# A change to a kernel

A Trainium2 kernel in Tile. Each change is traced through the code before it is run; then its result is given, and at the end why.

## The inputs

From the reference program:

~~~python
D_MODEL = 2048
BATCH = 1
SEQ = 128
DEPTH = 1
DEC_BATCH = 1
DEC_SEQ = 512
PAST_LEN = 128
GRID_W = 64
N_HEADS = 8
QK_NOPE_DIM = 128
ROPE_DIM = 64
V_DIM = 128
KV_RANK = 256
ATTN_W = N_HEADS * V_DIM
CONV_W = D_MODEL - ATTN_W
CONV_K = 3
Q_COLS = N_HEADS * (QK_NOPE_DIM + ROPE_DIM)
IN_COLS = Q_COLS + KV_RANK + ROPE_DIM + 3 * CONV_W
D_FF = -(-8 * D_MODEL // (3 * 256)) * 256
Q_BLOCK = 128
ROPE_THETA = 10000.0
EPS = 1e-6
kernel_name = "hybrid_mla_shortconv_diffusion_step"
_drawn_inputs = setup_inputs
def setup_inputs(seed: int = 0) -> dict:
    key = jax.random.key(seed)
    ks = jax.random.split(key, 24)
    f32 = jnp.float32
    def nrm(k, shape, s=1.0):
        return jax.random.normal(k, shape, f32) * s
    def gain(k, shape):
        return 1.0 + 0.05 * jax.random.normal(k, shape, f32)
    return {
        'x_prompt': nrm(ks[0], (BATCH, SEQ, D_MODEL)),
        'x_sample': nrm(ks[1], (DEC_BATCH, DEC_SEQ, D_MODEL)),
        'cache_ckv': nrm(ks[2], (DEC_BATCH, DEPTH, PAST_LEN, KV_RANK)),
        'cache_krope': nrm(ks[3], (DEC_BATCH, DEPTH, PAST_LEN, ROPE_DIM)),
        'c': nrm(ks[4], (DEC_BATCH, D_MODEL)),
        'c_ctx': nrm(ks[5], (D_MODEL,)),
        'w_ada': nrm(ks[6], (DEPTH, D_MODEL, 6 * D_MODEL), 0.5 * D_MODEL ** -0.5),
        'b_ada': nrm(ks[7], (DEPTH, 6 * D_MODEL), 0.02),
        'g_norm1': gain(ks[8], (DEPTH, D_MODEL)),
        'w_in': nrm(ks[9], (DEPTH, D_MODEL, IN_COLS), D_MODEL ** -0.5),
        'g_kv': gain(ks[10], (DEPTH, KV_RANK)),
        'w_uk': nrm(ks[11], (DEPTH, KV_RANK, N_HEADS, QK_NOPE_DIM), KV_RANK ** -0.5),
        'w_uv': nrm(ks[12], (DEPTH, KV_RANK, N_HEADS, V_DIM), KV_RANK ** -0.5),
        'w_conv': nrm(ks[13], (DEPTH, CONV_K, CONV_W), CONV_K ** -0.5),
        'g_attn_out': gain(ks[14], (DEPTH, ATTN_W)),
        'g_conv_out': gain(ks[15], (DEPTH, CONV_W)),
        'w_out': nrm(ks[16], (DEPTH, D_MODEL, D_MODEL), D_MODEL ** -0.5),
        'g_norm2': gain(ks[17], (DEPTH, D_MODEL)),
        'w_gate_up': nrm(ks[18], (DEPTH, D_MODEL, 2 * D_FF), D_MODEL ** -0.5),
        'w_down': nrm(ks[19], (DEPTH, D_FF, D_MODEL), D_FF ** -0.5),
        'g_final': gain(ks[20], (D_MODEL,)),
    }
def setup_inputs(seed=0):
    import zlib
    import numpy as np
    out = dict(_drawn_inputs(seed))
    spreads = {}
    factors = {'cache_krope': 3.351, 'g_attn_out': 5.654, 'g_conv_out': 5.62, 'g_norm2': 4.099}
    for name, (base, spread) in spreads.items():
        noise = np.random.default_rng([zlib.crc32(name.encode()), seed]).standard_normal(out[name].shape)
        drawn = base * np.exp(spread * noise) if base else spread * noise
        out[name] = __import__('jax').numpy.asarray(drawn.astype(out[name].dtype))
    for name, factor in factors.items():
        out[name] = (out[name] * factor).astype(out[name].dtype)
    return out
~~~

## The kernel

This version passes the check below. Parts that the changes do not touch are left out, as marked.

~~~python
from contextlib import ExitStack
import numpy as np
import concourse.bacc as bacc
import concourse.bass as bass
import concourse.tile as tile
from concourse import mybir
from concourse.bass_utils import run_bass_kernel_spmd
F32 = mybir.dt.float32
F32R = mybir.dt.float32r
AF = mybir.ActivationFunctionType
ALU = mybir.AluOpType
AX = mybir.AxisListType
P = 128
D = 2048
KT = D // P
NH = 8
NOPE = 128
ROPE = 64
KVR = 256
CW = 1024
# ... lines 21 to 37 stand in the diff
    n = 0
    for name, w in names:
        _OFF[name] = (n, n + w)
        n += w
    return n
NFIRST = _columns(("bada1", 2 * 32), ("g1", 2 * KT), ("gkv", 2), ("ctx", 2 * P), ("ctxkr", P), ("sel", 4))
NCONST = _columns(("bada2", 2 * 64), ("g2", 2 * KT), ("gattn", 8), ("gconv", 8), ("gfin", KT), ("wconv", 24), ("ident", P))
# ... lines 45 to 65 stand in the diff
        return tagged(name, shape, bufs)
    def psA():
        return psum.tile([P, 2, 512], F32, name="psA", tag="psA", bufs=2)
    def psB():
        return psum.tile([P, 512], F32, name="psB", tag="psB", bufs=4)
    def sam(t):
        return t[:, :, 0:256]
    def pro(t):
        return t[:, :, 256:320]
    def row(t):
        return t[:, :, 0:320]
    def two(ap, n):
        return ap.rearrange("p (j n) -> p j n", j=2)
    PARTS = ((0, sam), (1, pro))
    def last_of(engine):
        return next(i for i in reversed(nc.cur_bb.bb.instructions) if i.engine == engine.engine)
    class after:
        def __init__(self, *ins):
            self.c = [tc.issue_after(i) for i in ins]
        def __enter__(self):
            for c in self.c:
                c.__enter__()
        def __exit__(self, *e):
            for c in self.c:
                c.__exit__(*e)
    def split(hi, lo, src):
        A.copy(hi, src)
        return V.tensor_tensor(lo, src, hi.bitcast(F32), op=ALU.subtract)
    def split_mul(hi, lo, src, s):
# ... lines 95 to 107 stand in the diff
            for j in halves:
                newest[T] = T.matmul(out[:, j, 0:n], w[p], x[q][:, j, 0:n], start=first and i == 0, stop=last and i == 2).ins
    def fetch(dst, src):
        with after(newest[nc.sync]):
            newest[nc.sync] = nc.sync.dma_start(dst, src).ins
    newest = {}
    cc = pool.tile([P, KT, 2], F32, name="cc")
    newest[nc.sync] = nc.sync.dma_start(cc, a["cc"]).ins
    const = pool.tile([P, NCONST], F32, name="const")
    const1 = R(F32, (P, NFIRST))
    def cst(name, *dims):
        lo, hi = _OFF[name]
        ap = (const1 if name in ("bada1", "g1", "gkv", "ctx", "ctxkr", "sel") else const)[:, lo:hi]
        if len(dims) == 2:
            ap = ap.rearrange("p (a b) -> p a b", a=dims[0])
        return ap
    ident = cst("ident")
    bada = cst("bada2", 64, 2)
    ones = pool.tile([P, P], F32, name="ones")
    G.memset(ones, 1.0)
    eps = pool.tile([P, 1], F32, name="eps")
    G.memset(eps, EPS)
    sc = pool.tile([P, KT, 2], F32, name="sc")
# ... lines 131 to 135 left out
    mod2 = pool.tile([P, 64, 2], F32, name="mod2")
    def rstd(ssq, width, halves=(0, 1), out=None, wide=False):
# ... lines 138 to 140 left out
        ps = {j: pa[:, j, 0:320] if wide else psB()[:, 0:320] for j in halves}
        for j in halves:
            T.matmul(ps[j], ones, ssq[:, j, :], start=True, stop=True)
        for j in halves:
            A.activation(t[:, j, :], ps[j], AF.Ln, bias=eps, scale=1.0 / width)
            V.tensor_scalar(v[:, j, :], ps[j], 1.0 / width, EPS, op0=ALU.mult, op1=ALU.add)
        hs = slice(halves[0], halves[-1] + 1)
        vv, tt, oo = v[:, hs, :], t[:, hs, :], out[:, hs, :]
        A.activation(oo, tt, AF.Exp, scale=-0.5)
        V.tensor_tensor(tt, oo, oo, op=ALU.mult)
        V.scalar_tensor_tensor(tt, tt, -0.5, vv, op0=ALU.mult, op1=ALU.mult)
        V.scalar_tensor_tensor(oo, tt, 1.5, oo, op0=ALU.add, op1=ALU.mult)
        return out
    def add_sq(acc, t, first, e=G):
        if first:
            A.activation(acc, t, AF.Square)
        else:
            q = T2()
            qv = q if len(t.shape) == 3 else q[:, 0, :]
            A.activation(qv, t, AF.Square)
            e.tensor_tensor(acc, acc, qv, op=ALU.add)
    def ada1(g):
# ... lines 163 to 173 stand in the diff
                for j in range(4):
                    T.matmul(pb[32 * j:32 * j + 32, 0:P], scp[:, 4 * q + 2 * i + j // 2, :],
                             ws[i][:, j // 2, (j % 2) * P:(j % 2 + 1) * P], start=q + i == 0, stop=q + i == 4)
        if g == 0:
            fetch(const1, a["const1"])
        ev = small([P, 256], "ev", 1)
        A.copy(ev[:, 0:P], pb[:, 0:P])
        T.matmul(pb[:, 256:260], ev[:, 0:P], cst("sel"), start=True, stop=True)
        b = cst("bada1").rearrange("p (s k v) -> p k s v", s=2, v=2)[:, g]
# ... lines 183 to 200 stand in the diff
        yield
        with after(newest[T]):
            pb = psB()
            for v in range(2):
                for j in range(4):
                    T.matmul(pb[32 * j:32 * j + 32, v * P:(v + 1) * P], ones[:, 0:32], acc[v][:, j * P:(j + 1) * P],
                             start=True, stop=True)
            ev = small([P, 256], "ev", 1)
            A.copy(ev, pb[:, 0:256])
        yield
        with after(newest[T]):
            for v in range(2):
                T.transpose(pb[:, 256 + v * P:256 + (v + 1) * P], ev[:, v * P:(v + 1) * P], ident)
            col = pb[:, 256:512].rearrange("p (v j x) -> p j v x", v=2, j=4)[:, :, :, 0]
            fs = slice(4 * b, 4 * b + 4)
            V.tensor_tensor(mod2[:, fs, :], col, bada[:, 4 * b:4 * b + 4, :], op=ALU.add)
            if 8 <= b < 12:
                g = cst("g2", KT, 2)[:, 4 * (b - 8):4 * (b - 8) + 4, :]
                V.scalar_tensor_tensor(mod2[:, fs, :], mod2[:, fs, :], 1.0, g, op0=ALU.add, op1=ALU.mult)
    def ada2_steps():
        prev = iter(())
        for b in (0, 1, 2, 3, 4, 8, 5, 9, 6, 10, 7, 11, 12, 13, 14, 15):
            gen = ada2(b)
            for _ in range(16):
                next(gen)
                next(prev, None)
                yield b
            prev = gen
        for _ in prev:
# ... lines 230 to 237 stand in the diff
    def rest_of_background():
        for _ in steps:
            pass
    def modulate(xk, sh, sc_):
        hi, lo = R(F32R, (P, 2, 322)), R(F32R, (P, 2, 322))
        for v, f in PARTS:
            split_mul(f(hi), f(lo), f(xk), sc_[:, v:v + 1])
# ... lines 245 to 258 stand in the diff
        o = R() if out is None else None
        for v, f in PARTS:
            A.activation(f(o) if out is None else out[v], f(t), AF.Identity, bias=c2[:, v:v + 1])
        return o
    hs = []
    part = [None] * NEARLY
    ssq = R()
    for k in GROUPS[0]:
        ada1(k)
    for gi, ks in enumerate(GROUPS):
        ws = {}
# ... lines 270 to 288 stand in the diff
            else:
                V.tensor_tensor(part[m], ps[:, :, 0:322], part[m], op=ALU.add)
    r1 = rstd(ssq, D)
    nc.sync.dma_start(const, a["const"])
    cos, sin = R(F32, (P, 2, 256)), R(F32, (P, 2, 256))
    nc.sync.dma_start(cos, a["rope"][0])
    nc.sync.dma_start(sin, a["rope"][1])
    def rope(p):
        o, t = R(), T2(F32, (P, 2, 256))
        V.tensor_tensor(sam(o), sam(p), cos, op=ALU.mult)
        for q in range(4):
            i, o_ = 32 * q, 32 * (q ^ 1)
            V.tensor_tensor(t[o_:o_ + 32], sam(p)[i:i + 32], sin[i:i + 32], op=ALU.mult)
        V.tensor_tensor(sam(o), sam(o), t, op=ALU.add)
# ... lines 303 to 311 stand in the diff
        q = R()
        add_sq(q, ps[0], True)
        add_sq(q, ps[1], False, V)
        rk = rstd(q, KVR)
        ctx = cst("ctx", 2, P)
        for i in range(2):
            n = T1()
            V.scalar_tensor_tensor(n, ps[i], cst("gkv")[:, i:i + 1], rk, op0=ALU.mult, op1=ALU.mult)
            split(ckv_h[i][:, 0:128], ckv_l[i][:, 0:128], ctx[:, i, :])
            split(two(ckv_h[i][:, 128:640], 256), two(ckv_l[i][:, 128:640], 256), sam(n))
            A.copy(two(ckvp[:, i, :], 64), pro(n))
        nc.scalar.dma_start(a["o_ckv"], ckvp)
    def early_kr():
        ko = rope(finish(part[2], r1))
        split(kr_h[:, 0:128], kr_l[:, 0:128], cst("ctxkr"))
        split(two(kr_h[:, 128:640], 256), two(kr_l[:, 128:640], 256), sam(ko))
        for i in range(2):
            G.memset(krp[i], 0.0)
            A.copy(two(krp[i][64 * i:64 * i + 64, :], 64), pro(ko)[64 * i:64 * i + 64])
        nc.scalar.dma_start(a["o_kr"], krp[0][0:64, :])
    def early_qr():
        qr.append(rope(finish(part[3 + len(qr)], r1)))
    def early_qn():
        qn.append(finish(part[7], r1))
# ... lines 336 to 354 stand in the diff
        finish(proj(a["w_rest"][3 * c], hs, n=322), r1, seq(z))
        t, c2 = scaled(proj(a["w_rest"][3 * c + 1], hs, n=322), r1)
        for v, f in PARTS:
            V.scalar_tensor_tensor(seq(z)[v], f(t), c2[:, v:v + 1], seq(z)[v], op0=ALU.add, op1=ALU.mult)
        A.mul(y, z, wcv[:, c, 1:2])
        for lo, hi in ((0, S), (S, 640)):
            V.scalar_tensor_tensor(y[:, lo + 1:hi], z[:, lo:hi - 1], wcv[:, c, 0:1], y[:, lo + 1:hi],
                                   op0=ALU.mult, op1=ALU.add)
            V.scalar_tensor_tensor(y[:, lo:hi - 1], z[:, lo + 1:hi], wcv[:, c, 2:3], y[:, lo:hi - 1],
                                   op0=ALU.mult, op1=ALU.add)
# ... lines 365 to 371 stand in the diff
    for h in range(1, NH):
        qn.append(finish(proj(a["w_rest"][23 + h], hs, n=322), r1))
    del hs
# ... lines 375 to 381 stand in the diff
            for r in range(2):
                mm3(ps, [t[:, r, cs] for t in uk], (two(ckv_h[r], 320), two(ckv_l[r], 320)), r == 0, r == 1)
            kh, kl = R(F32R), R(F32R)
            split(kh, kl, row(ps))
# ... lines 386 to 392 stand in the diff
        for t0 in (0, 2, 4):
            n = min(2, 5 - t0)
            pb = psB()
            pv = pb.rearrange("p (t e d) -> p t e d", t=2, e=2)
            for t in range(t0, t0 + n):
                out = pb[:, (t - t0) * 256:(t - t0 + 1) * 256]
                ts = slice(t * P, (t + 1) * P)
                for r in range(2):
                    T.matmul(out, ckv_h[r][:, ts], uv[0][:, r, :], start=r == 0, stop=False)
                    T.matmul(out, ckv_h[r][:, ts], uv[1][:, r, :], start=False, stop=False)
                    T.matmul(out, ckv_l[r][:, ts], uv[0][:, r, :], start=False, stop=r == 1)
            for e in range(2):
                split(vh[e][:, t0:t0 + n, :], vl[e][:, t0:t0 + n, :], pv[:, 0:n, e, :])
# ... lines 406 to 414 stand in the diff
        pr, e = h // 2, h % 2
        qh, ql, qs = R(F32R, (P, S)), R(F32R, (P, S)), R(F32R, (P, S))
        split_mul(two(qh, 256), two(ql, 256), sam(qn[h]), SCALE)
        a0, b0 = 64 * e, 64 * (1 - e)
        split_mul(two(qs[a0:a0 + 64, :], 256), two(qs[b0:b0 + 64, :], 256), sam(qr[pr])[a0:a0 + 64], SCALE)
        qp = small([P, C], "qnp")
        A.mul(two(qp, 64), pro(qn[h]), SCALE)
# ... lines 422 to 428 stand in the diff
        V.tensor_scalar(p, p, sm, None, op0=ALU.mult)
    attn = []
    assq = R()
    def scores(h, k, q, qrp, j):
        kh, kl, kp = k
        qh, ql, qs, qnp = q
        out = []
        for t in (2 * j, 2 * j + 1):
            ts = slice(t * P, (t + 1) * P)
            ps = psA()
# ... lines 439 to 445 stand in the diff
            pb = psB()
            T.matmul(pb[:, 0:C], qnp, kp, start=True, stop=False)
            T.matmul(pb[:, 0:C], qrp, krp[h % 2], start=False, stop=True)
            p = small([P, C], "pp")
            softmax(pb[:, 0:C], p)
            out.append(p)
        return out
    def values(h, v, j, p):
        vh, vl, vp = v
        if j == 0:
            attn.append(R())
        o = attn[h]
        po = psB()
        for k0 in (0, 2, 4):
            n = min(2, 5 - k0)
            pb = psB()
# ... lines 462 to 468 stand in the diff
                    T.matmul(po[:, 0:256], st[:, k0 + k, :], mv[:, k, :], start=k0 + k == 0 and i == 0,
                             stop=k0 + k == 4 and i == 2)
        A.copy(o[:, j, 0:256], po[:, 0:256])
        if j:
            pb = psB()
            T.transpose(pb[:, 0:C], p[2], ident)
            pt = small([P, C], "pt")
            A.copy(pt, pb[:, 0:C])
            T.matmul(pb[:, 256:256 + C], vp, pt, start=True, stop=True)
            A.copy(pro(o), two(pb[:, 256:256 + C], 64))
            add_sq(assq, o, h == 0)
    def gain(t, g):
        hl = R(F32R), R(F32R)
        split_mul(*hl, t, g)
        return hl
    credit[1] = RATES[1]
    kv = kv_pair(0)
    k = kv[0](0)
    with after(last_of(A), last_of(V)):
# ... lines 488 to 490 left out
    for h in range(NH):
        for j in range(2):
            p = scores(h, k, q, kv[2], j)
            todo.append((h, kv[1][h % 2], j, p))
            if len(todo) > LAG:
                values(*todo.pop(0))
            if h == 6 and j == 0:
                late = list(anchor)
# ... lines 499 to 504 left out
    while todo:
        values(*todo.pop(0))
    def add_gated(ps, r, m):
        t = T1()
        V.tensor_tensor(t, row(ps), r, op=ALU.mult)
        for v, f in PARTS:
            V.scalar_tensor_tensor(f(x1[m]), f(t), mod2[:, m, v:v + 1], f(x1[m]), op0=ALU.mult, op1=ALU.add)
    x1 = []
    credit[1] = RATES[2]
    na = []
# ... lines 515 to 521 stand in the diff
            nc.sync.dma_start(x1[m], a["x"][m])
            add_gated(ps, rc, m)
            if m >= 8:
                with after(last_of(A), last_of(V)):
                    na.append(gain(attn.pop(0), cst("gattn")[:, m - 8:m - 7]))
            if m == 12:
# ... lines 528 to 619 stand in the diff
        col = ps[:, n:n + c]
        for i in range(c):
            T.matmul(col[:, i:i + 1], ssq[:, i * P:(i + 1) * P], ones[:, 0:1], start=True, stop=True)
        A.activation(t, col, AF.Sqrt, bias=eps, scale=1.0 / D)
        V.tensor_scalar(v, col, 1.0 / D, EPS, op0=ALU.mult, op1=ALU.add)
        V.reciprocal(y, t)
        V.tensor_tensor(t, y, y, op=ALU.mult)
        V.scalar_tensor_tensor(t, t, -0.5, v, op0=ALU.mult, op1=ALU.mult)
        V.scalar_tensor_tensor(y, t, 1.5, y, op0=ALU.add, op1=ALU.mult)
        for i in range(c):
# ... lines 630 to 636 stand in the diff
        nc.sync.dma_start(a["o_y"][:, ms[0]:ms[-1] + 1, off:off + n], o)
# ... lines 638 to 644 stand in the diff
                for i, (p, q) in enumerate(((0, 0), (0, 1), (1, 0))):
                    T.matmul(two(pb[:, 0:n], n // 2), ws[m][p][:, kk, :], mids[kk][q][:, :, c0:c1],
                             start=kk + i == 0, stop=kk == CHUNK - 1 and i == 2)
            newest[T] = last_of(T)
            for v, lo, hi in ((0, c0, min(c1, 256)), (1, 256, c1)):
                if lo < hi:
                    xo = x1[m][:, :, lo:hi]
                    V.scalar_tensor_tensor(xo, two(pb[:, 0:n], n // 2)[:, :, lo - c0:hi - c0], mod2[:, 48 + m, v:v + 1], xo,
                                           op0=ALU.mult, op1=ALU.add)
            sq = two(fssq if m == 0 else T2(F32, (P, n)), n // 2)
            A.activation(sq, x1[m][:, :, c0:c1], AF.Square)
            newest[V] = last_of(V)
            if m:
                e = V if m > KT - 3 else G
                e.tensor_tensor(two(fssq, n // 2), two(fssq, n // 2), sq, op=ALU.add)
            if off and m == 2:
                with after(newest[T]):
                    rf = rstd_tokens(last, 384)
            if off and 4 <= m < KT - 2:
                with after(newest[V]):
                    for i in range((m - 4) * KT // 10, (m - 3) * KT // 10):
                        out_y([i], slice(128, 320), 384, 0, rf)
        last = fssq
# ... lines 668 to 675 stand in the diff
    s = np.zeros((P, 4), np.float32)
    for j in range(4):
        for v in range(2):
            s[32 * j + v, 2 * (j % 2) + v] = 1.0
    return s
def _tables():
    rows = S // GRID_W
    row = np.repeat(np.arange(rows, dtype=np.float32), GRID_W)
    col = np.tile(np.arange(GRID_W, dtype=np.float32), rows)
    nf = ROPE // 4
    inv = np.float32(10000.0) ** (-np.arange(nf, dtype=np.float32) / np.float32(nf))
    ang = np.concatenate([row[:, None] * inv, col[:, None] * inv], axis=-1).astype(np.float32)
    cos, sin = np.cos(ang).T, np.sin(ang).T
    return np.ascontiguousarray(np.stack([np.concatenate([cos] * 4), np.concatenate([sin, -sin] * 2)])
                                .reshape(2, P, 2, 256).astype(np.float32))
def _arrays(i):
    i = {k: np.asarray(v) for k, v in i.items()}
    d = {}
    xs, xp = i["x_sample"][0], i["x_prompt"][0]
    x = np.concatenate([xs[:256], xp[:64], xs[256:], xp[64:]])
# ... lines 696 to 705 left out
    ], axis=1))
    d["const"] = np.ascontiguousarray(np.concatenate([
        bada[:, 64:], dup(i["g_norm2"][0]), _feat(i["g_attn_out"][0]), _feat(i["g_conv_out"][0]), _feat(i["g_final"]),
        i["w_conv"][0].T.reshape(8, P, 3).transpose(1, 0, 2).reshape(P, -1),
        np.eye(P, dtype=np.float32),
    ], axis=1))
    d["cc"] = np.ascontiguousarray(np.stack([_feat(i["c"][0]), _feat(i["c_ctx"])], axis=2))
    wa = i["w_ada"][0]
    d["ada1"] = np.ascontiguousarray(wa[:, :2 * D].reshape(4, 4, P, 2, KT, P).transpose(4, 0, 2, 1, 3, 5)
                                     .reshape(KT, 4, P, 4, 256))
    d["ada2"] = np.ascontiguousarray(wa[:, 2 * D:].reshape(8, 2, P, 16, 512).transpose(3, 0, 2, 1, 4))
# ... lines 717 to 720 left out
    heads = w[:, :o1].reshape(D, NH, QK)
    kr = w[:, o2:o3]
    early = np.concatenate([w[:, o1:o2], kr, kr, heads[:, :, NOPE:].reshape(D, -1), heads[:, :NEARLY - 7, :NOPE].reshape(D, -1)], axis=1)
    d["w_early"] = np.ascontiguousarray(early.reshape(KT, P, NEARLY, P))
    bg, cg, u = (w[:, o3 + n * CW:o3 + (n + 1) * CW].reshape(D, 8, P) for n in range(3))
    trip = np.stack([u, cg, bg], axis=2).reshape(D, -1)
    d["w_rest"] = _cols(np.concatenate([trip, heads[:, NEARLY - 7:, :NOPE].reshape(D, -1)], axis=1), 39 - NEARLY)
    uk, uv = i["w_uk"][0].reshape(2, P, 4, 256), i["w_uv"][0].reshape(2, P, 4, 256)
# ... lines 729 to 737 stand in the diff
def kernel(**inputs):
    arrays = _arrays(inputs)
    nc = bacc.Bacc("TRN2", target_bir_lowering=False, num_devices=1, dynamic_dma_scratch_size=1024)
    aps = {n: nc.dram_tensor(n, v.shape, F32, kind="ExternalInput").ap() for n, v in arrays.items()}
    for n, s in _OUTS.items():
        aps[n] = nc.dram_tensor(n, s, F32, kind="ExternalOutput").ap()
    build(nc, aps)
    res = run_bass_kernel_spmd(nc, [arrays], core_ids=[0]).results[0]
    y = res["o_y"].transpose(1, 0, 2).reshape(D, S + C)
    a, b = y[:, :384].reshape(D, 2, 192), y[:, 384:].reshape(D, 2, P)
    ys = np.ascontiguousarray(np.concatenate([b, a[:, :, :P]], axis=2).reshape(D, S).T)[None]
    yp = np.ascontiguousarray(a[:, :, P:].reshape(D, C).T)[None]
    ckv = np.ascontiguousarray(res["o_ckv"].transpose(2, 1, 0).reshape(C, KVR))[None, None]
    kr = np.ascontiguousarray(res["o_kr"].T)[None, None]
    return yp, ys, ckv, kr
~~~

## The check

Each version is built for the chip and then run in the instruction-level simulator with its race detector on. The run must end, and the outputs must be finite and agree with the reference within bounds. A version can fail by a data race, a semaphore race, a deadlock, NaN or inf, wrong values, a read of memory that it has not written, or a refusal by the build. The simulator fills memory that was never written with NaN and refuses most reads of bytes that still belong to an earlier tile. Tile gives a tile its slot at its first write; tiles of one tag take their slots in the order in which the code first writes them, while other ready work may be reordered; a deadlock over slots is found when the kernel is built. The race detector takes semaphore waits and drains, with what follows from them, as order. Queue order serves between TensorE's matmuls and transposes, except in the row-tile case below; on another engine it does not order a compute instruction's write after an earlier compute instruction's read, whatever the distance. It also counts as data races, when nothing orders them, two engines on one PSUM bank and 32-partition quadrant, reads included; two matmuls from different row tiles of one tiling mode into one bank and quadrant; and two Pool instructions in which different Q7 cores both read or both write the same 16 partitions, the cores being counted from each operand's start partition. A wait on an engine's compute instruction covers its earlier compute instructions. Most reads of SBUF or PSUM bytes last written under another tensor's name are refused, padding included.

## Change 1, to the kernel above

~~~diff
--- before.py
+++ after.py
@@ -21,17 +21,21 @@
 DFF = 5632
 NMID = DFF // P
 CHUNK = 4
-NCH = NMID // CHUNK
+NU = KT // 4
+ND_U = (NMID - CHUNK) // 4
+WINDOW = KT // 2
 S = 512
 C = 128
 QK = NOPE + ROPE
 SCALE = QK ** -0.5
 EPS = 1e-6
 GRID_W = 64
-NR, NT = 55, 6
+NR, NT, ND = 57, 3, 6
 NEARLY = 8
 GROUPS = [(0,), (1,)] + [(k, k + 1) for k in range(2, KT, 2)]
-RATES = (1.3, 0.0, 1.3, 0.5, 1.0)
+RATES = (1.22, 0.0, 1.22, 0.0, 0.25)
+PRODUCTS = (("p1", 0, "b11", 322), ("p2", 1, "b21", 322), ("p6", 5, "t2", 322), ("p7", 3, "t3", 322),
+            ("p4", 2, "t4", 322), ("p5", 4, "n1", 320), ("p3", 6, "b22", 320))
 LAG = 1
 _OFF = {}
 def _columns(*names):
@@ -45,21 +49,22 @@
 def build(nc, a):
     with tile.TileContext(nc, schedule_with_timeline_sim=True) as tc, ExitStack() as es:
         pool = es.enter_context(tc.tile_pool(name="sb", bufs=1))
-        psum = es.enter_context(tc.tile_pool(name="ps", bufs=1, space=bass.MemoryType.PSUM))
-        _emit(nc, tc, pool, psum, a)
-class _Halves:
-    def __init__(self, t0, t1):
-        self.t = (t0, t1)
-    def __getitem__(self, key):
-        return self.t[key[1]][key[0], key[2]]
-def _emit(nc, tc, pool, psum, a):
+        dram = es.enter_context(tc.tile_pool(name="dr", bufs=1, space=bass.MemoryType.DRAM))
+        _emit(nc, tc, pool, dram, a)
+def _emit(nc, tc, pool, dram, a):
     V, A, T, G = nc.vector, nc.scalar, nc.tensor, nc.gpsimd
+    psums = ExitStack()
+    psum = psums.enter_context(tc.tile_pool(name="ps", bufs=1, space=bass.MemoryType.PSUM, reuse_waits="tile"))
     def R(dtype=F32, shape=(P, 2, 320), name="r"):
         return pool.tile(list(shape), dtype, name=name, tag="R", bufs=NR)
     def T1(dtype=F32, shape=(P, 2, 320), name="t1"):
         return pool.tile(list(shape), dtype, name=name, tag="T1", bufs=NT)
     def T2(dtype=F32, shape=(P, 2, 320), name="t2"):
         return pool.tile(list(shape), dtype, name=name, tag="T2", bufs=NT)
+    def brief(n, name):
+        return pool.tile([P, n], F32, name=name, tag="D", bufs=ND)
+    def dr(name, shape):
+        return dram.tile(list(shape), F32, name=name, tag=name, bufs=1)
     def tagged(tag, shape, bufs, dtype=F32):
         return pool.tile(list(shape), dtype, name=tag, tag=tag, bufs=bufs)
     def small(shape, name, bufs=2):
@@ -95,13 +100,13 @@
         A.mul(hi, src, s)
         V.scalar_tensor_tensor(lo, src, s, hi.bitcast(F32), op0=ALU.mult, op1=ALU.subtract)
     def load(src, shape):
-        raw = tagged("wr", shape, 3)
+        raw = tagged("wr", shape, 2)
         nc.sync.dma_start(raw, src)
         return raw
     def wsplit(raw):
-        hi, lo = tagged("wh", raw.shape, 4, F32R), tagged("wl", raw.shape, 4, F32R)
+        hi, lo = tagged("wh", raw.shape, 2, F32R), tagged("wl", raw.shape, 2, F32R)
         newest[V] = split(hi, lo, raw).ins
-        background()
+        background(2)
         return hi, lo
     def mm3(out, w, x, first, last, n=320, halves=(0, 1)):
         for i, (p, q) in enumerate(((0, 0), (0, 1), (1, 0))):
@@ -163,11 +168,11 @@
         pb = psB()
         for q in range(4):
             if q % 2:
-                ws = [T2(F32, (P, 2, 256)) for _ in range(2)]
+                ws = [R(F32, (P, 2, 256)) for _ in range(2)]
                 for i in range(2):
                     fetch(ws[i], a["ada1"][g, q, :, 2 * i:2 * i + 2])
             else:
-                w = tagged("wr", (P, 4, 256), 3)
+                w = tagged("wr", (P, 4, 256), 2)
                 fetch(w, a["ada1"][g, q])
                 ws = [w[:, 0:2], w[:, 2:4]]
             for i in range(2):
@@ -183,18 +188,19 @@
         V.tensor_tensor(mod1[:, g], two(pb[:, 256:260], 2), b, op=ALU.add)
         V.scalar_tensor_tensor(mod1[:, g, 1], mod1[:, g, 1], 1.0, cst("g1", KT, 2)[:, g, :], op0=ALU.add, op1=ALU.mult)
     def ada2(b):
-        acc = [tagged("acc", (P, 512), 2) for _ in range(2)]
+        acc = [brief(512, "acc") for _ in range(2)]
         for q in range(8):
-            w = tagged("aw", (P, 2, 512), 2)
-            nc.sync.dma_start(w, a["ada2"][b, q])
+            ws = [brief(512, "aw") for _ in range(2)]
+            for kk in range(2):
+                nc.sync.dma_start(ws[kk], a["ada2"][b, q, :, kk])
             for kk in range(2):
                 k = 2 * q + kk
                 with after(newest[V]):
                     for v in range(2):
                         if k == 0:
-                            V.tensor_scalar(acc[v], w[:, kk], sc[:, k, v:v + 1], None, op0=ALU.mult)
+                            V.tensor_scalar(acc[v], ws[kk], sc[:, k, v:v + 1], None, op0=ALU.mult)
                         else:
-                            V.scalar_tensor_tensor(acc[v], w[:, kk], sc[:, k, v:v + 1], acc[v],
+                            V.scalar_tensor_tensor(acc[v], ws[kk], sc[:, k, v:v + 1], acc[v],
                                                    op0=ALU.mult, op1=ALU.add)
                 yield
         yield
@@ -230,8 +236,8 @@
             yield b
     steps = ada2_steps()
     credit = [0.0, 0.0]
-    def background():
-        credit[0] += credit[1]
+    def background(n):
+        credit[0] += n * credit[1]
         while credit[0] >= 1:
             credit[0] -= 1
             next(steps, None)
@@ -245,14 +251,9 @@
         split(hi[:, :, 320:322], lo[:, :, 320:322], sh.unsqueeze(2).broadcast_to([P, 2, 2]))
         return hi, lo
     def scaled(ps, r, out=None):
-        t, c2 = out or T1(), small([P, 2], "c2", 4)
-        if isinstance(ps, _Halves):
-            for j in range(2):
-                V.tensor_tensor(t[:, j, :], ps[:, j, 0:320], r[:, j, :], op=ALU.mult)
-                V.tensor_copy(c2[:, j:j + 1], ps[:, j, 320:321])
-        else:
-            V.tensor_tensor(t, row(ps), r, op=ALU.mult)
-            V.tensor_copy(c2, ps[:, :, 320])
+        t, c2 = out or T1(), small([P, 2], "c2", 3)
+        V.tensor_tensor(t, row(ps), r, op=ALU.mult)
+        V.tensor_copy(c2, ps[:, :, 320])
         return t, c2
     def finish(ps, r, out=None):
         t, c2 = scaled(ps, r)
@@ -270,19 +271,21 @@
         for k in ks:
             x = T1()
             fetch(x, a["x"][k])
-            raw = tagged("aw", (P, NEARLY, P), 2)
-            fetch(raw, a["w_early"][k])
+            raw = [R(F32, (P, 4, P)) for _ in range(2)]
+            for i in range(2):
+                fetch(raw[i], a["w_early"][k][:, 4 * i:4 * i + 4])
             hs.append(modulate(x, mod1[:, k, 0], mod1[:, k, 1]))
             add_sq(ssq, x, k == 0)
+            ws[k] = [tagged(n, (P, NEARLY, P), 2, F32R) for n in ("wh", "wl")]
             for i in range(2):
-                ws[k, i] = wsplit(raw[:, 4 * i:4 * i + 4, :])
+                newest[V] = split(*(t[:, 4 * i:4 * i + 4, :] for t in ws[k]), raw[i]).ins
         if gi + 1 < len(GROUPS):
             for k in GROUPS[gi + 1]:
                 ada1(k)
         for m in range(NEARLY):
             ps = psA()
             for k in ks:
-                mm3(ps, [t[:, m % 4, :] for t in ws[k, m // 4]], hs[k], k == ks[0], k == ks[-1], 322)
+                mm3(ps, [t[:, m, :] for t in ws[k]], hs[k], k == ks[0], k == ks[-1], 322)
             if gi == 0:
                 part[m] = R(F32, (P, 2, 322))
                 V.tensor_copy(part[m], ps[:, :, 0:322])
@@ -303,9 +306,10 @@
         A.copy(pro(o), pro(p))
         return o
     ckv_h, ckv_l = [R(F32R, (P, 640)) for _ in range(2)], [R(F32R, (P, 640)) for _ in range(2)]
-    ckvp = pool.tile([P, 2, C], F32, name="ckvp")
+    prompt = R(F32, (P, 4, C))
+    ckvp = prompt[:, 0:2, :]
     kr_h, kr_l = R(F32R, (P, 640)), R(F32R, (P, 640))
-    krp = [pool.tile([P, C], F32, name=f"krp{i}") for i in range(2)]
+    krp = [prompt[:, 2 + i, :] for i in range(2)]
     qr, qn = [], []
     def early_ckv():
         ps = [finish(part[i], r1) for i in range(2)]
@@ -336,19 +340,18 @@
     early = [early_ckv, early_kr, early_qr, early_qr, early_qr, early_qr, early_qn]
     def proj(w, xs, pieces=(0, 1), n=320):
         ps = psA()
-        for i in pieces:
-            raw = load(w[i], (P, 8, P))
-            for kk in range(8):
-                if kk % 4 == 0:
-                    ws = wsplit(raw[:, kk:kk + 4, :])
-                mm3(ps, [t[:, kk % 4, :] for t in ws], xs[8 * (i - pieces[0]) + kk], i == pieces[0] and kk == 0,
-                    i == pieces[-1] and kk == 7, n)
+        lo, hi = 8 * pieces[0], 8 * pieces[-1] + 8
+        raw = load(w[:, lo:hi], (P, hi - lo, P))
+        for k in range(hi - lo):
+            if k % 8 == 0:
+                ws = wsplit(raw[:, k:k + 8, :])
+            mm3(ps, [t[:, k % 8, :] for t in ws], xs[k], k == 0, k == hi - lo - 1, n)
         return ps
     def seq(t):
         return two(t[:, 0:S], 256), two(t[:, S:640], 64)
     credit[1] = RATES[0]
     wcv = cst("wconv", 8, 3)
-    conv = []
+    conv = [dr(f"conv{c}", (P, 640)) for c in range(8)]
     cssq = R()
     for c in range(8):
         z, y = T2(F32, (P, 640)), T2(F32, (P, 640))
@@ -365,7 +368,7 @@
         t, c2 = scaled(proj(a["w_rest"][3 * c + 2], hs, n=322), r1, R())
         for v, f in PARTS:
             V.scalar_tensor_tensor(f(t), f(t), c2[:, v:v + 1], seq(y)[v], op0=ALU.add, op1=ALU.mult)
-        conv.append(t)
+        nc.scalar.dma_start(two(conv[c], 320), t)
         if early:
             early.pop(0)()
         add_sq(cssq, t, c == 0)
@@ -375,7 +378,9 @@
     rc = rstd(cssq, CW, out=cssq)
     def kv_pair(pr):
         raw = load(a["w_kv"][pr], (P, 2, 2, 256))
-        uk, uv = wsplit(raw[:, 0]), wsplit(raw[:, 1])
+        both = wsplit(raw)
+        uk, uv = [t[:, 0] for t in both], [t[:, 1] for t in both]
+        pk = R(F32, (P, 5, C))
         def keys(e):
             cs = slice(e * P, (e + 1) * P)
             ps = psA()
@@ -386,7 +391,7 @@
             pb = psB()
             for r in range(2):
                 T.matmul(pb[:, 0:C], raw[:, 0, r, cs], ckvp[:, r, :], start=r == 0, stop=r == 1)
-            kp = small([P, C], "kp")
+            kp = pk[:, e, :]
             A.copy(kp, pb[:, 0:C])
             return kh, kl, kp
         vh, vl = [R(F32R, (P, 5, P)) for _ in range(2)], [R(F32R, (P, 5, P)) for _ in range(2)]
@@ -406,9 +411,9 @@
         pb = psB()
         for r in range(2):
             T.matmul(pb[:, 0:256], ckvp[:, r, :], raw[:, 1, r, :], start=r == 0, stop=r == 1)
-        vp = small([P, 256], "vp")
+        vp = pk[:, 2:4, :].rearrange("p a b -> p (a b)")
         A.copy(vp, pb[:, 0:256])
-        qp = small([P, C], "qrp")
+        qp = pk[:, 4, :]
         A.mul(two(qp, 64), pro(qr[pr]), SCALE)
         return keys, [(vh[e], vl[e], vp[:, e * P:(e + 1) * P]) for e in range(2)], qp
     def q_split(h):
@@ -422,7 +427,7 @@
         return qh, ql, qs, qp
     anchor = []
     def softmax(s, p):
-        nm, sm = small([P, 1], "nm", 4), small([P, 1], "sm", 4)
+        nm, sm = small([P, 1], "nm", 3), small([P, 1], "sm", 3)
         i = V.tensor_reduce(nm, s, axis=AX.XY if len(s.shape) == 3 else AX.X, op=ALU.max, negate=True)
         anchor[:] = [A.activation(p, s, AF.Exp, bias=nm, accum_out=sm).ins, i.ins]
         V.reciprocal(sm, sm)
@@ -439,7 +444,7 @@
             for i, (st, mv) in enumerate(((qh, kh), (qh, kl), (ql, kh), (qs, two(kr_h, 320)), (qs, two(kr_l, 320)))):
                 for i2 in range(2):
                     T.matmul(ps[:, i2, 0:320], st[:, ts], mv[:, i2, :], start=i == 0, stop=i == 4)
-            p = T1()
+            p = R()
             softmax(row(ps), p)
             out.append(p.rearrange("p a b -> p (a b)"))
         if j:
@@ -462,7 +467,7 @@
             for k in range(n):
                 for t in range(2):
                     T.transpose(pb[:, k * 256 + t * P:k * 256 + (t + 1) * P], p[t][:, (k0 + k) * P:(k0 + k + 1) * P], ident)
-            ph, pl = T2(F32R, (P, 2, 256)), T2(F32R, (P, 2, 256))
+            ph, pl = T1(F32R, (P, 2, 256)), T2(F32R, (P, 2, 256))
             split(ph[:, 0:n, :], pl[:, 0:n, :], two(pb, 256)[:, 0:n, :])
             for k in range(n):
                 for i, (st, mv) in enumerate(((vh, ph), (vh, pl), (vl, ph))):
@@ -515,7 +520,9 @@
     with after(*late):
         nv = []
         for k in range(8):
-            nv.append(gain(conv.pop(0), cst("gconv")[:, k:k + 1]))
+            t = R()
+            nc.sync.dma_start(t, two(conv[k], 320))
+            nv.append(gain(t, cst("gconv")[:, k:k + 1]))
         for m in range(KT):
             ps = proj(a["w_out"][m], nv, (0,))
             x1.append(R())
@@ -528,92 +535,160 @@
                 with after(newest[T]):
                     ra = rstd(assq, CW, out=assq)
     del nv
+    def splits(xs, n, wide):
+        (b1, b2), e = xs, G if wide else V
+        ta, tb = T1(F32, (P, 2, n)), T2(F32, (P, 2, n))
+        e.tensor_tensor(ta[:, 0], b1[:, 1], b2[:, 1], op=ALU.subtract)
+        e.tensor_tensor(ta[:, 1], b1[:, 1], b1[:, 0], op=ALU.subtract)
+        e.tensor_tensor(tb[:, 0], b2[:, 1], ta[:, 1], op=ALU.subtract)
+        e.tensor_tensor(tb[:, 1], b2[:, 0], tb[:, 0], op=ALU.subtract)
+        out = {}
+        one = R(F32R, (P, 2, n))
+        split(one[:, 0], one[:, 1], b1[:, 0])
+        out["b11"] = one[:, 0], one[:, 1]
+        for t, names in ((b2, ("b21", "b22")), (ta, ("t3", "n1")), (tb, ("t2", "t4"))):
+            hi, lo = R(F32R, (P, 2, n)), R(F32R, (P, 2, n))
+            split(hi, lo, t)
+            for k, name in enumerate(names):
+                out[name] = hi[:, k], lo[:, k]
+        return out
     ssq = R()
-    hs = []
-    ps2, raw2, ws2 = [], [], []
-    def first_two(k):
-        if k == 0:
-            ps2.extend(_Halves(psB(), psB()) for _ in range(2))
-        if k % 8 == 0:
-            raw2[:] = [load(a["w_gu"][m, k // 8], (P, 8, P)) for m in range(2)]
-        if k % 4 == 0:
-            ws2[:] = [wsplit(t[:, k % 8:k % 8 + 4, :]) for t in raw2]
-        for m in range(2):
-            mm3(ps2[m], [w[:, k % 4, :] for w in ws2[m]], hs[k], k == 0, k == KT - 1, 322)
+    hs, us = [], []
+    x1d = [dr(f"x1_{m}", (P, 640)) for m in range(KT)]
     credit[1] = RATES[3]
     for m in range(KT):
         add_gated(proj(a["w_out"][m], na, (1,)), ra, m)
         add_sq(ssq, x1[m], m == 0, G if m < KT - 2 else V)
-        hs.append(modulate(x1[m], mod2[:, 16 + m, :], mod2[:, 32 + m, :]))
-        if m >= 8:
-            first_two(m - 8)
-    for k in range(8, KT):
-        first_two(k)
-    del na
+        u = (T1 if m % 2 else T2)(F32, (P, 2, 322))
+        for v, f in PARTS:
+            A.mul(f(u), f(x1[m]), mod2[:, 32 + m, v:v + 1])
+        G.tensor_copy(u[:, 0, 320:322], mod2[:, 16 + m, :])
+        G.memset(u[:, 1, 320:322], 0.0)
+        nc.scalar.dma_start(two(x1d[m], 320), x1[m])
+        us.append(u)
+        if m % 2:
+            hs.append(splits(us, 322, False))
+            us = []
+    del na, x1
     r2 = rstd(ssq, D, wide=True)
-    def gate(ps, r=None):
-        s = R()
-        if r is None:
-            A.activation(s, row(ps), AF.Silu)
+    psums.close()
+    psum = psums.enter_context(tc.tile_pool(name="ps8", bufs=1, space=bass.MemoryType.PSUM, reuse_waits="tile"))
+    def psB():
+        return psum.tile([P, 512], F32, name="bank", tag="bank", bufs=8)
+    def weights(src):
+        q = tagged("wr", (P, 2, 8, P), 2)
+        nc.sync.dma_start(q[:, :, 0:4, :], src)
+        V.tensor_tensor(q[:, :, 4:6, :], q[:, :, 1:4:2, :], q[:, :, 0:1, :].broadcast_to([P, 2, 2, P]), op=ALU.add)
+        V.tensor_tensor(q[:, :, 6, :], q[:, :, 5, :], q[:, :, 1, :], op=ALU.add)
+        V.tensor_tensor(q[:, :, 7, :], q[:, :, 6, :], q[:, :, 2, :], op=ALU.add)
+        hi, lo = tagged("wh", (P, 2, 7, P), 2, F32R), tagged("wl", (P, 2, 7, P), 2, F32R)
+        newest[V] = split(hi, lo, q[:, :, 1:8, :]).ins
+        background(2)
+        return hi, lo
+    def seven(units):
+        ps = {}
+        for u, (src, xs) in enumerate(units):
+            w = weights(src)
+            for name, i, x, n in PRODUCTS:
+                if u == 0:
+                    ps[name] = psB()
+                n = min(n, xs[0][x][0].shape[-1])
+                for kp in range(2):
+                    for t, (p, q) in enumerate(((0, 0), (0, 1), (1, 0))):
+                        newest[T] = T.matmul(ps[name][:, 0:n], w[p][:, kp, i, :], xs[kp][x][q][:, 0:n],
+                                             start=u + kp + t == 0, stop=u == len(units) - 1 and kp + t == 3).ins
+        return ps
+    mid = [dr(f"mid{i}", (P, 640)) for i in range(NMID)]
+    credit[1] = RATES[4]
+    for i in range(NMID):
+        ps = seven([(a["w_gu"][i, u], hs[2 * u:2 * u + 2]) for u in range(NU)])
+        e0, e1 = T1(F32, (P, 2, 322)), T2(F32, (P, 2, 322))
+        g, up = T1(F32, (P, 2, 322)), T2(F32, (P, 2, 322))
+        t, u2, u3, u4 = e0[:, 0], e0[:, 1], e1[:, 0], e1[:, 1, 0:320]
+        A.copy(t, ps["p1"][:, 0:322])
+        V.tensor_tensor(g[:, 0], ps["p2"][:, 0:322], t, op=ALU.add)
+        V.tensor_tensor(u2, t, ps["p6"][:, 0:322], op=ALU.subtract)
+        V.tensor_tensor(u3, u2, ps["p7"][:, 0:322], op=ALU.subtract)
+        V.tensor_tensor(up[:, 0], ps["p4"][:, 0:322], u3, op=ALU.subtract)
+        V.tensor_tensor(u4, u2[:, 0:320], ps["p5"][:, 0:320], op=ALU.subtract)
+        V.tensor_tensor(up[:, 1, 0:320], ps["p5"][:, 0:320], u3[:, 0:320], op=ALU.subtract)
+        V.tensor_tensor(g[:, 1, 0:320], ps["p3"][:, 0:320], u4, op=ALU.add)
+        G.tensor_tensor(row(g), row(g), r2, op=ALU.mult)
+        G.tensor_tensor(row(up), row(up), r2, op=ALU.mult)
+        for v, f in PARTS:
+            A.activation(f(g), f(g), AF.Silu, bias=g[:, 0, 320 + v:321 + v])
+            V.scalar_tensor_tensor(f(up), f(up), up[:, 0, 320 + v:321 + v], f(g), op0=ALU.add, op1=ALU.mult)
+        nc.scalar.dma_start(two(mid[i], 320), row(up))
+    del hs, r2
+    rest_of_background()
+    y = [[dr(f"y{mp}_{i}", (P, 640)) for i in range(2)] for mp in range(KT // 2)]
+    there = {}
+    visits = 2 * (ND_U - 1) + WINDOW
+    for n in range(visits):
+        mp = n % (KT // 2)
+        first = n < KT // 2
+        if n % 2 == 0 and n // 2 < ND_U:
+            xs = []
+            for k in range(2):
+                bs = T1(), T2()
+                for e in range(2):
+                    nc.sync.dma_start(bs[e], two(mid[4 * (n // 2) + 2 * k + e], 320))
+                xs.append(splits(bs, 320, True))
+            there[n // 2] = xs
+        units = [u for u in there if 2 * u <= n < 2 * u + WINDOW]
+        ps = seven([(a["w_down"][u, n - 2 * u], there[u]) for u in units])
+        for u in units:
+            if n == 2 * u + WINDOW - 1:
+                del there[u]
+        ps = {k: p[:, 0:320] for k, p in ps.items()}
+        ya, yb = T1(), T2()
+        t, u2, u3, u4 = (brief(320, x) for x in ("e0", "e1", "e2", "e3"))
+        A.copy(t, ps["p1"])
+        V.tensor_tensor(u2, t, ps["p6"], op=ALU.subtract)
+        if first:
+            V.tensor_tensor(ya[:, 0], ps["p2"], t, op=ALU.add)
         else:
-            t, c2 = scaled(ps, r)
+            for i, yt in enumerate((ya, yb)):
+                nc.sync.dma_start(yt, two(y[mp][i], 320))
+            G.tensor_tensor(ya[:, 0], ya[:, 0], t, op=ALU.add)
+            V.tensor_tensor(ya[:, 0], ps["p2"], ya[:, 0], op=ALU.add)
+        V.tensor_tensor(u3, u2, ps["p7"], op=ALU.subtract)
+        if first:
+            V.tensor_tensor(yb[:, 0], ps["p4"], u3, op=ALU.subtract)
+            V.tensor_tensor(yb[:, 1], ps["p5"], u3, op=ALU.subtract)
+            V.tensor_tensor(u4, u2, ps["p5"], op=ALU.subtract)
+            V.tensor_tensor(ya[:, 1], ps["p3"], u4, op=ALU.add)
+        else:
+            G.tensor_tensor(yb, yb, u3.unsqueeze(1).broadcast_to([P, 2, 320]), op=ALU.subtract)
+            V.tensor_tensor(u4, u2, ps["p5"], op=ALU.subtract)
+            V.tensor_tensor(yb[:, 0], ps["p4"], yb[:, 0], op=ALU.add)
+            V.tensor_tensor(yb[:, 1], ps["p5"], yb[:, 1], op=ALU.add)
+            G.tensor_tensor(ya[:, 1], ya[:, 1], u4, op=ALU.add)
+            V.tensor_tensor(ya[:, 1], ps["p3"], ya[:, 1], op=ALU.add)
+        for i, yt in enumerate((ya, yb)):
+            nc.scalar.dma_start(two(y[mp][i], 320), yt)
+    x1 = [None] * KT
+    for n in range(visits - KT // 2, visits):
+        for i in range(2):
+            m = 2 * (n % (KT // 2)) + i
+            x1[m], t = R(), (T1 if i else T2)()
+            nc.sync.dma_start(x1[m], two(x1d[m], 320))
+            nc.sync.dma_start(t, two(y[m // 2][i], 320))
             for v, f in PARTS:
-                A.activation(f(s), f(t), AF.Silu, bias=c2[:, v:v + 1])
-        return s
-    def up(s, ps, r=None):
-        if r is None:
-            V.tensor_tensor(s, row(ps), s, op=ALU.mult)
-        else:
-            t, c2 = scaled(ps, r)
-            for v, f in PARTS:
-                V.scalar_tensor_tensor(f(s), f(t), c2[:, v:v + 1], f(s), op0=ALU.add, op1=ALU.mult)
-        hl = T1(F32R), T2(F32R)
-        split(*hl, s)
-        return hl
-    credit[1] = RATES[4]
-    mids = [up(gate(ps2[0], r2), ps2[1], r2)]
-    del ps2
-    def mid(m, r=None):
-        n = 320 if r is None else 322
-        s = gate(proj(a["w_gu"][2 * m], hs, n=n), r)
-        return up(s, proj(a["w_gu"][2 * m + 1], hs, n=n), r)
-    def add_down(ps, m):
-        for v, f in PARTS:
-            V.scalar_tensor_tensor(f(x1[m]), f(ps), mod2[:, 48 + m, v:v + 1], f(x1[m]), op0=ALU.mult, op1=ALU.add)
-    def down(c, mids, mps):
-        for mp in mps:
-            raw = load(a["w_down"][c, mp], (P, 2, CHUNK, P))
-            for e in range(2):
-                ps = psA()
-                ws = wsplit(raw[:, e])
-                for kk in range(CHUNK):
-                    mm3(ps, [t[:, kk, :] for t in ws], mids[kk], kk == 0, kk == CHUNK - 1)
-                add_down(ps, 2 * mp + e)
-    mids += [mid(i, r2) for i in range(1, CHUNK)]
-    prev, mids = mids, [mid(CHUNK, r2)]
-    rest_of_background()
-    for mp in range(8):
-        for k in (2 * mp, 2 * mp + 1):
-            xr, h = T1(), T2()
-            V.tensor_tensor(xr, x1[k], r2, op=ALU.mult)
-            for v, f in PARTS:
-                A.activation(f(h), f(xr), AF.Identity, bias=mod2[:, 16 + k, v:v + 1], scale=mod2[:, 32 + k, v:v + 1])
-            hs[k] = R(F32R), R(F32R)
-            split(*hs[k], h)
-        down(0, prev, (mp,))
-    for c in range(1, NCH):
-        if c > 1:
-            mids = [mid(CHUNK * c)]
-            down(c - 1, prev, range(8))
-        mids += [mid(CHUNK * c + i) for i in range(1, CHUNK)]
-        prev = mids
+                V.scalar_tensor_tensor(f(x1[m]), f(t), mod2[:, 48 + m, v:v + 1], f(x1[m]), op0=ALU.mult, op1=ALU.add)
+    mids = []
+    for i in range(CHUNK):
+        t = (T1 if i % 2 else T2)()
+        nc.sync.dma_start(t, two(mid[NMID - CHUNK + i], 320))
+        mids.append((R(F32R), R(F32R)))
+        split(*mids[i], t)
     ws = []
     for mp in range(8):
-        raw = load(a["w_down"][NCH - 1, mp], (P, 2, CHUNK, P))
+        raw = tagged("wr", (P, 2, CHUNK, P), 2)
+        nc.sync.dma_start(raw, a["w_tail"][mp])
         for e in range(2):
-            hl = [t.rearrange("p a b -> p (a b)")[:, 0:512].rearrange("p (k m) -> p k m", m=P) for t in hs[2 * mp + e]]
-            split(*hl, raw[:, e])
-            ws.append(hl)
+            ws.append((R(F32R, (P, CHUNK, P)), R(F32R, (P, CHUNK, P))))
+            split(*ws[-1], raw[:, e])
     def rstd_tokens(ssq, n):
         ps, c = psB(), n // P
         v, t, y = (small([P, 3], s)[:, 0:c] for s in ("rv", "rt", "ry"))
@@ -630,7 +705,7 @@
             T.matmul(ps[:, i * P:(i + 1) * P], y[:, i:i + 1].broadcast_to([P, P]), ident, start=True, stop=True)
         return ps[:, 0:n]
     def out_y(ms, cs, n, off, rf):
-        o = R(F32, (P, len(ms), n), "o")
+        o = brief(len(ms) * n, "o").rearrange("p (m n) -> p m n", m=len(ms))
         for i, m in enumerate(ms):
             V.scalar_tensor_tensor(two(o[:, i], n // 2), x1[m][:, :, cs], cst("gfin")[:, m:m + 1], two(rf, n // 2),
                                    op0=ALU.mult, op1=ALU.mult)
@@ -638,7 +713,7 @@
     rf = None
     for c0, c1, off in ((128, 320, 0), (0, 128, 384)):
         n = 2 * (c1 - c0)
-        fssq = R(F32, (P, n))
+        fssq = brief(n, "fssq")
         for m in range(KT):
             pb = psB()
             for kk in range(CHUNK):
@@ -668,8 +743,11 @@
     rf = rstd_tokens(last, 256)
     for ms in ([0], [1], [2, 3], [4, 5], [6, 7], [8, 9], [10, 11], [12, 13], [14], [15]):
         out_y(ms, slice(0, 128), 256, 384, rf)
+    psums.close()
 def _cols(w, m):
-    return np.ascontiguousarray(w.reshape(2, 8, P, m, P).transpose(3, 0, 2, 1, 4))
+    return np.ascontiguousarray(w.reshape(KT, P, m, P).transpose(2, 1, 0, 3))
+def _blocks(w):
+    return np.stack([w[..., 0, 1, :], w[..., 0, 0, :], w[..., 1, 0, :], w[..., 1, 1, :]], axis=-2)
 def _feat(v):
     return v.reshape(-1, P).T
 def _select():
@@ -729,9 +807,13 @@
     d["w_kv"] = np.ascontiguousarray(np.stack([uk, uv]).transpose(3, 2, 0, 1, 4))
     wo = i["w_out"][0]
     d["w_out"] = _cols(np.concatenate([wo[CW:], wo[:CW]]), KT)
-    gu = i["w_gate_up"][0].reshape(D, 2, NMID, P).transpose(0, 2, 1, 3).reshape(D, -1)
-    d["w_gu"] = _cols(gu, 2 * NMID)
-    d["w_down"] = np.ascontiguousarray(i["w_down"][0].reshape(NCH, CHUNK, P, 8, 2, P).transpose(0, 3, 2, 4, 1, 5))
+    gu = i["w_gate_up"][0].reshape(NU, 2, 2, P, 2, NMID, P).transpose(5, 0, 3, 1, 2, 4, 6)
+    d["w_gu"] = np.ascontiguousarray(_blocks(gu))
+    wd = i["w_down"][0]
+    dn = wd[:ND_U * 4 * P].reshape(ND_U, 2, 2, P, KT // 2, 2, P).transpose(0, 4, 3, 1, 2, 5, 6)
+    order = (2 * np.arange(ND_U)[:, None] + np.arange(WINDOW)) % (KT // 2)
+    d["w_down"] = np.ascontiguousarray(_blocks(dn[np.arange(ND_U)[:, None], order]))
+    d["w_tail"] = np.ascontiguousarray(wd[ND_U * 4 * P:].reshape(CHUNK, P, 8, 2, P).transpose(2, 1, 3, 0, 4))
     d["rope"] = _tables()
     return d
 _OUTS = {"o_y": (P, KT, S + C), "o_ckv": (P, 2, C), "o_kr": (ROPE, C)}
~~~

### Trace

1. The diff, hunk by hunk.
 - Constants: `NR, NT, ND = 57, 3, 6`, `RATES = (1.22, 0.0, 1.22, 0.0, 0.25)`, `PRODUCTS`.
 - Pools: a DRAM pool, a PSUM pool that can be closed, tag D through `brief`.
 - `load`/`wsplit`: 2 buffers each, `background(2)` per call.
 - `ada1`: two weight tiles move to R. `ada2`: `acc` and `aw` move to tag D.
 - `background(n)` adds `n * credit[1]`. `scaled` loses `_Halves`, and c2 has 3 buffers.
 - Early projections: `raw` in R, wh/wl as (P, 8, P), no `wsplit`.
 - `prompt` in R holds ckvp and krp. `proj` uses one load and one `wsplit` per 8 K-tiles.
 - conv goes to DRAM and back. `pk` holds kp, vp, qp. Probabilities move to R.
 - Phase after attention: `u` tiles, `splits`, x1 to DRAM.
 - PSUM is reopened with 8 banks. Gate/up and down use seven products. y and mid go through DRAM, then the tail and the host layouts.

2. Is the seven-product algebra right? `_blocks` orders q0=A21, q1=A11, q2=A12, q3=A22. Then q4=A11+A21, q5=A21+A22, q6=q5+A11, q7=q6+A12. `splits` gives t3=B12-B22, n1=B12-B11, t2=B22-n1, t4=B21-t2.
 u3 = p1-p6-p7 expands to -A21·B11 - A22·B11 + A22·B12 - A22·B22. So p4-u3 = A21·B11+A22·B21 and p5-u3 = A21·B12+A22·B22. p1-p6-p5+p3 = A11·B12+A12·B22. All four blocks are correct. Columns 320:322 are needed only for half 0, and p1, p2, p4, p6, p7 carry 322. The second half is filled by `G.memset(u[:, 1, 320:322], 0.0)`. Closed.

3. Down schedule. ND_U=10, WINDOW=8, visits=26. At n, unit u reads `a["w_down"][u, n - 2 * u]`, whose host order is (2u+n-2u)%8 = n%8. At n=6, units 0 to 3 are live: 4·14=56 R slots, within 57. At n=8, unit 4 reuses unit 0's slots, last read at n=7, and the T1/T2 tiles of n=7 come earlier in tag order. Closed.

4. PSUM: each product has its own bank. `start` is true only at u+kp+t==0, and `stop` at the last unit with kp+t==3. The Trainium skill says `first_mm` clears a whole bank × quadrant; no two groups share a bank here. Each VectorE op has at most one PSUM input and GpSimd has none. Closed.

5. Slots after attention. Live at m=9: na 16, ra and ssq 2, x1[10..15] 6, four earlier pairs 28, so 52. The pair needs 7 and 5 are free. x1[10] and x1[11] leave for DRAM and supply two. Pair 5 then gets only two, from x1[12] and x1[13], and T1 fills with u11, ta and u13. Does m=14 hang? Its `t` waits for T1, but `proj` for m=14 and m=15 needs no T1 tile, only the two psA tiles and the wr, wh and wl buffers, which earlier matmuls free. Those matmuls end na's use and free 16 slots. At the end 56 + 1 = 57. Tight, and it closes.

6. Space, with each slot rounded up to 32 bytes: R 57·2592=147744; T1/T2 6·2592=15552; wr 16384; wh/wl 4·7168=28672; D 12288; together 220640. Before: 142560+30720+12288+16384+8192+4096=214240, plus 6144 for ckvp, krp, kp, vp and qrp, which now live in R. Growth is about 256 bytes less the c2/nm/sm savings. The visible rest is about 7 KB, giving near 228 KB against 229376-1024, about 228.2 KB. It fits on the printed lines; the left-out lines could only add a little.

7. Tag D in `ada2`: previous acc 2, new acc 2, ws 2, so 6 of 6. The previous acc is read by its 19th step, early in the next block, and progress needs no seventh slot. Closed.

8. Who writes mod2 before it is read? The writer is the last part of `ada2(b)`, which runs only as `background`, or later `rest_of_background()`, advances `steps`. A block has 16 yields in its loop, then the hunk's final `yield` and the printed `yield` before the matmuls, then one after the copy of ev. The mod2 write therefore comes at the block's 20th `next`, which is step 4 of the following block.
 The order is 0,1,2,3,4,8,5,9,6,10,7,11,... Block 11 is the twelfth: its loop steps are 177 to 192, and its mod2 write is at step 196.

9. Steps taken by the time of phase 3:
 - Phase 0, rate 1.22: 24 conv projections and 7 qn projections make 31, each with 16 K-tiles and two `wsplit`, so 62 calls · 2 · 1.22 = 151.28.
 - Attention: `RATES[1]` is 0, so `kv_pair` adds nothing.
 - Phase 2: 16 projections with `(0,)`, 8 K-tiles, one `wsplit` each: 16 · 2 · 1.22 = 39.04.
 - Total credit 190.32, so 190 steps.
 - Phase 3: `credit[1] = RATES[3]` is 0.0, so no further step.
 The constants before the change gave 124·1.3 + 32·1.3 = 202.8, which is past 196, so this counting agrees with the passing kernel. The early groups ran at credit 0 both before and after.

10. Readers in phase 3: `A.mul(f(u), f(x1[m]), mod2[:, 32 + m, v:v + 1])`. For m=0, column 32 is block 8, long done. For m=11, column 43 is block 10, written by step 16·10+4=164. For m=12 to 15, columns 44 to 47 are block 11, due at step 196, and 190 have been emitted. The shift `mod2[:, 16 + m, :]` reaches column 31, block 7, written at step 180: good. The gate `mod2[:, m]` uses blocks 0 to 3: good.

11. Could anything else fill columns 44 to 47? Program order decides Tile's dependences, so a write emitted later in the mid loop (rate 0.25) or by `rest_of_background()` comes after the read. mod2 is allocated with no memset on the next printed lines; lines 131 to 135 come before its allocation. Lines 488 to 490 and 499 to 504 are left out, and no printed line shows a step there. Would the later write be ordered before the read anyway? No: it would be recorded as a write after that read.

12. Weighing. Slots, space, banks and algebra close. The reads of mod2[:, 44..47] from m=12 on precede their only writer on every schedule. The simulator holds NaN in those bytes, which were never written. The forecast is a read of memory never written, met first at m=12 of the second w_out pass.

Verdict before the run: it reads memory that it has not written, or goes out of bounds (chance of passing: 10 in 100).

### Result

The version read memory that it had not written, or went out of bounds.

~~~text
RuntimeError: Attempt to read data for sbuf tensor mod2_77 (id: 14) accessed memory that's uninitialized
~~~

## Trying a fix

Steps 9 to 11 found this fault: the message's `mod2_77` is the tile `mod2`, whose block 11 is still unwritten when phase 3 reads it. The rates 1.22 are too low. A repair needs at least 196 steps before phase 3; the old 1.3 supplies 202.

~~~diff
--- before.py
+++ after.py
@@ -34,5 +34,5 @@
 NEARLY = 8
 GROUPS = [(0,), (1,)] + [(k, k + 1) for k in range(2, KT, 2)]
-RATES = (1.22, 0.0, 1.22, 0.0, 0.25)
+RATES = (1.3, 0.0, 1.3, 0.0, 0.25)
 PRODUCTS = (("p1", 0, "b11", 322), ("p2", 1, "b21", 322), ("p6", 5, "t2", 322), ("p7", 3, "t3", 322),
             ("p4", 2, "t4", 322), ("p5", 4, "n1", 320), ("p3", 6, "b22", 320))
~~~

The 156 units of credit at 1.3 give 202 steps, so block 11 is written at step 196, ahead of phase 3. The pause falls at step 10 of block 12, so no `pb` is open across `psums.close()`. Tile counts and space stay the same. The remaining risk is a race or a wrong value in the seven-product phases, which the first run may not have reached. Chance of passing: 83 in 100.

The patched version passed the check.

The run confirms that the old rate cures the fault; the patched version was not run on a chip. It gives up the change's lowering of both 1.22 rates, adds no ordering device, and keeps the rest. "A repair needs at least 196 steps before phase 3" is too strict: they are needed before the reads at m=12. A `RATES[3]` of 0.25 gives 6.5 more credit by then, 196.82 in all; untested.

## Why change 1 failed

The message and the check give the first half of the rule, that memory must be written before reads like these; the other half is Tile's: it takes a write emitted later in the program as coming after the read, not before it. Before the change, 124·1.3 + 32·1.3 = 202.8 of credit put the write ahead of these reads. A chip would be harmed (not run): by the code, the scale comes from whatever those bytes held, so results would be wrong.

The trace in hindsight. Steps 8 to 10 decided it, and they hold on a recount. The patched version keeps all the code of steps 2 to 7 and passes, so the doubts over algebra, slots, banks and space close in the simulator. Step 6's total rests on "The visible rest is about 7 KB" and left-out lines, and step 11 on lines 488 to 490 and 499 to 504 holding no extra step; the patched version, which changes only rates, agrees with the second without proving it.

To carry over. When a change alters the rate or the call count that drives a background generator, recount the steps emitted before each consumer, including the generator's tail that runs in the next block, and compare with the step that writes the columns read.
